# A change to a kernel

A Trainium2 kernel in Tile for eight cores. Each change is traced through the code before it is run; then its result is given, and at the end why.

## The inputs

From the reference program:

~~~python
D_MODEL = 1024
BATCH = 1
SEQ = 1024
DEPTH = 1
GDN_HEADS = 8
GDN_DK = 128
GDN_DV = 128
GDN_CONV = 4
GDN_CHUNK = 64
MLA_HEADS = 8
MLA_Q_RANK = 384
MLA_KV_RANK = 256
MLA_NOPE = 128
MLA_ROPE = 64
MLA_V = 128
ROPE_THETA = 10000.0
Q_BLOCK = 128
D_FF = 2816
FFN_CONV = 3
EPS = 1e-6
SPLIT_SIZES = (
    3 * GDN_HEADS * GDN_DK if GDN_DK == GDN_DV else 2 * GDN_HEADS * GDN_DK + GDN_HEADS * GDN_DV,
    GDN_HEADS * GDN_DV,
    GDN_HEADS,
    GDN_HEADS,
    MLA_Q_RANK,
    MLA_KV_RANK,
    MLA_ROPE,
    D_MODEL,
    D_MODEL,
)
D_IN = sum(SPLIT_SIZES)
kernel_name = "hybrid_gdn_mla_convffn_block"
_drawn_inputs = setup_float32
def setup_float32(seed: int = 0) -> dict:
    key = jax.random.key(0)
    ks = jax.random.split(key, 24)
    L, D = DEPTH, D_MODEL
    nrm = lambda k, shape, fan: jax.random.normal(k, shape, jnp.float32) * (fan ** -0.5)
    gain = lambda k, n: 1.0 + 0.05 * jax.random.normal(k, (L, n), jnp.float32)
    a_log = jnp.log(jax.random.uniform(ks[3], (L, GDN_HEADS), jnp.float32, 1.0, 16.0))
    dt = jnp.exp(jax.random.uniform(ks[4], (L, GDN_HEADS), jnp.float32, math.log(1e-3), math.log(1e-1)))
    dt_bias = dt + jnp.log(-jnp.expm1(-dt))
    return {
        "x": jax.random.normal(ks[0], (BATCH, SEQ, D), jnp.float32),
        "norm_mix_g": gain(ks[1], D),
        "w_in": nrm(ks[2], (L, D, D_IN), D),
        "conv_qkv_w": nrm(ks[5], (L, GDN_CONV, SPLIT_SIZES[0]), GDN_CONV),
        "gdn_a_log": a_log,
        "gdn_dt_bias": dt_bias,
        "gdn_norm_g": gain(ks[6], GDN_DV),
        "mla_q_norm_g": gain(ks[7], MLA_Q_RANK),
        "w_uq": nrm(ks[8], (L, MLA_Q_RANK, MLA_HEADS * (MLA_NOPE + MLA_ROPE)), MLA_Q_RANK),
        "mla_kv_norm_g": gain(ks[9], MLA_KV_RANK),
        "w_ukv": nrm(ks[10], (L, MLA_KV_RANK, MLA_HEADS * (MLA_NOPE + MLA_V)), MLA_KV_RANK),
        "w_o_gdn": nrm(ks[11], (L, GDN_HEADS * GDN_DV, D), GDN_HEADS * GDN_DV),
        "w_o_mla": nrm(ks[12], (L, MLA_HEADS * MLA_V, D), MLA_HEADS * MLA_V),
        "w_out": nrm(ks[13], (L, D, D), D),
        "norm_ffn_g": gain(ks[14], D),
        "w_up": nrm(ks[15], (L, D, 2 * D_FF), D),
        "conv_ffn_w": nrm(ks[16], (L, FFN_CONV, 2 * D_FF), FFN_CONV),
        "w_down": nrm(ks[17], (L, D_FF, D), D_FF),
        "norm_final_g": 1.0 + 0.05 * jax.random.normal(ks[18], (D,), jnp.float32),
    }
def setup_float32(seed=0):
    import zlib
    import numpy as np
    out = dict(_drawn_inputs(seed))
    spreads = {}
    factors = {'gdn_norm_g': 14.728, 'mla_q_norm_g': 8.0, 'mla_kv_norm_g': 8.0, 'norm_ffn_g': 5.809}
    for name, (base, spread) in spreads.items():
        noise = np.random.default_rng([zlib.crc32(name.encode()), seed]).standard_normal(out[name].shape)
        drawn = base * np.exp(spread * noise) if base else spread * noise
        out[name] = __import__('jax').numpy.asarray(drawn.astype(out[name].dtype))
    for name, factor in factors.items():
        out[name] = (out[name] * factor).astype(out[name].dtype)
    return out
def setup_inputs():
    return {k: jnp.asarray(v).astype(jnp.bfloat16) for k, v in setup_float32(0).items()}
~~~

## The kernel

This version passes the check below. Parts that the changes do not touch are left out, as marked.

~~~python
from contextlib import ExitStack
import numpy as np
import ml_dtypes
from concourse import mybir
import concourse.bass as bass
BF = mybir.dt.bfloat16
F = mybir.dt.float32
H = mybir.dt.float16
A = mybir.AluOpType
ACT = mybir.ActivationFunctionType
AX = mybir.AxisListType
GROUPS = [list(range(8))]
ALL = ("core_a", "core_b", "hbm")
NEG = -1.0e30
# ... lines 15 to 21 left out
def _tables():
    p = np.arange(128)
    J, I = p[:, None], p[None, :]
    ident = (J == I).astype(np.float32)
    mask_u = np.where(J > I, NEG, 0.0)
# ... lines 27 to 40 left out
    tri = (J <= I).astype(np.float32)
    return cb, rows, tri
def kernel(tc, ins, outs):
    nc = tc.nc
    pid = nc.partition_id()
# ... lines 46 to 48 left out
    tri_d = nc.inline_tensor(tri_np, name="tri_tab")
    x = ins["x"][0]
    w_in = ins["w_in"][0]
    SC = float((128 + 64) ** -0.5)
    with tc.sbuf_pool(name="cst", bufs=1) as C, tc.sbuf_pool(name="ring", bufs=6) as WR, \
            tc.sbuf_pool(name="wk", bufs=1) as W, \
            tc.sbuf_pool(name="sm", bufs=4) as SM, \
            tc.psum_pool(name="psa", bufs=2) as PA, tc.psum_pool(name="psb", bufs=4) as PB:
        phase0 = ExitStack()
# ... lines 58 to 64 stand in the diff
            n = 512 if dt == F else 1024
            return PB.tile([128, n], dt, name="psb", tag="psb")
        def bc(ap, n):
            return ap.unsqueeze(2).to_broadcast([ap.shape[0], ap.shape[1], n])
        def bm(ap, n):
            return ap.unsqueeze(1).to_broadcast([ap.shape[0], n, ap.shape[1]])
        def v3(ap, n=128):
            return ap.rearrange("p (a b) -> p a b", b=n)
        def nosync(inst, other):
            tc.add_manual_dep(inst.ins, other.ins.name, mybir.DependencyInfo(
                mybir.DependencyClass.NoSync, mybir.DependencyReason.DATA), reason="issue order")
        def sync_on(inst, other):
            tc.add_manual_dep(inst.ins, other.ins.name, mybir.DependencyInfo(
                mybir.DependencyClass.Sync, mybir.DependencyReason.DATA), reason="after")
        nc.scalar.preload_act_table_set("natural_log_exp_and_others")
        cb = C.tile([128, cb_np.shape[1]], BF, name="cb")
        NR = 8 + 8 + 3 + 2 + 1 + 12
        rowp = C.tile([NR, 128], BF, name="rowp")
        rowf = C.tile([44, 3, 128], BF, name="rowf")
# ... lines 84 to 109 stand in the diff
        nc.sync.dma_start(out=cb[:, 128:], in_=cb_d[:, 128:])
        wuq = W.tile([128, 3, 192], BF, name="wuq")
        nc.sync.dma_start(out=wuq[:], in_=ins["w_uq"][0].rearrange("(k p) c -> p k c", p=128))
# ... lines 113 to 120 stand in the diff
        def ring2(name, src):
            hs = []
            for i in range(2):
                t_ = ring(name + str(i))
# ... lines 125 to 133 stand in the diff
        mask_u = cb[:, 128:256]
        mask_q = cb[:, 256:384]
        lev = [cb[:, 384 + l * 128:512 + l * 128] for l in range(7)]
        rope = cb[:, 384 + 896:384 + 896 + 1024]
        onesb = C.tile([128, 128], BF, name="onesb")
        nc.gpsimd.memset(onesb[:], 1.0)
# ... lines 140 to 147 left out
        lnops = []
        def newton(out, in_, scale, eps):
# ... lines 150 to 154 left out
            nc.vector.tensor_scalar(y[:].bitcast(mybir.dt.int32), v[:].bitcast(mybir.dt.int32), -0.5, 1597463007.0, A.mult, A.add)
            for i in range(2):
                nc.vector.scalar_tensor_tensor(t[:], y[:], -0.5, y[:], A.mult, A.mult)
                nc.vector.tensor_tensor(t[:], t[:], v[:], A.mult)
                nc.vector.scalar_tensor_tensor(out if i == 1 else y[:], t[:], 1.5, y[:], A.add, A.mult)
        pcol_ps = psb(BF)
        nc.tensor.transpose(pcol_ps[:, 0:NR], rowp[:], ident[0:NR, 0:NR])
# ... lines 162 to 164 left out
        g_gdn = pcol[:, 21:22]
        ssx = C.tile([128, 4], F, name="ssx")
        nc.gpsimd.memset(ssx[:], 1.0)
# ... lines 168 to 174 stand in the diff
        newton(rx1[:], ssx[:, 0:1], 1.0 / 1024, 1e-6)
# ... lines 176 to 186 stand in the diff
        nc.gpsimd.memset(hT[:, :, 0:2], 0.0)
        hTo = W.tile([128, 8, 130], H, name="hTo")
        for m0 in (0, 3, 6):
            nm_ = min(3, 8 - m0)
            ps = psb()
            for m in range(nm_):
                k = m0 + m
                nc.tensor.matmul(ps[:, m * 130:m * 130 + 2], xh[:, k * 128:(k + 1) * 128], dgh[:], start=True, stop=True)
                nc.tensor.matmul(ps[:, m * 130 + 2:(m + 1) * 130], xo[:, k * 128:(k + 1) * 128], dgx[:, 8], start=True, stop=True)
            nc.vector.tensor_tensor(hTo[:, m0:m0 + nm_], v3(ps[:, 0:nm_ * 130], 130), bc(g_mix[:, m0:m0 + nm_], 130), A.mult)
        diag = P1.tile([128, 12, 128], BF, name="diag")
# ... lines 198 to 213 left out
        for n in range(8):
            for k in range(8):
                nc.tensor.matmul(pab[:, n * 16:(n + 1) * 16], hT[:, k, 2 + n * 128:130 + n * 128], wc[:, k, 0:16], start=k == 0, stop=k == 7)
        ab = C.tile([128, 8, 16], F, name="ab")
        nc.vector.tensor_copy(ab[:], v3(pab[:, 0:128], 16))
        abh = C.tile([128, 2, 8], F, name="abh")
        nc.vector.tensor_copy(abh[:, 0].unsqueeze(2), ab[:, :, bass.ds(pid, 1)])
        nc.vector.tensor_copy(abh[:, 1].unsqueeze(2), ab[:, :, bass.ds(pid + 8, 1)])
        pq = psb()
        pkv = psb()
        for k in range(8):
            nc.tensor.matmul(pq[:, 0:384], hTo[:, k, 2:130], wc[:, k, 16:400], start=k == 0, stop=k == 7)
        for k in range(8):
# ... lines 227 to 237 stand in the diff
        x1, x2 = pkv[:, 256:288], pkv[:, 288:320]
        cosn, sinn = rtab[:, 0:32], rtab[:, 32:64]
        nc.vector.tensor_tensor(kp[:, 0], x1, cosn, A.mult)
# ... lines 241 to 243 left out
        for d in range(2):
            nc.vector.tensor_tensor(cn[:, 640 + 64 * d:672 + 64 * d], kp[:, 0], kp[:, 1], A.subtract)
            nc.vector.tensor_tensor(cn[:, 672 + 64 * d:704 + 64 * d], kp[:, 2], kp[:, 3], A.add)
        pt = psb(H)
        for j in range(6):
            nc.tensor.transpose(pt[:, j * 128:(j + 1) * 128], cn[:, j * 128:(j + 1) * 128], identh)
        cmy = W.tile([128, 768], H, name="cmy")
        nc.vector.tensor_tensor(v3(cmy[:, 0:640]), v3(pt[:, 0:640]), bc(pcol[:, 16:21], 128), A.mult)
        nc.vector.tensor_copy(cmy[:, 640:768], pt[:, 640:768])
        cT = W.tile([128, 8, 768], H, name="cT")
# ... lines 254 to 259 stand in the diff
        nc.scalar.activation(ea[:], hdf[:, 0:1], ACT.Exp)
        xa = C.tile([128, 4, 8], F, name="xa")
        nc.vector.tensor_scalar(xa[:, 0], abh[:, 0], hdf[:, 1:2], None, A.add)
        nc.vector.tensor_scalar(xa[:, 1], xa[:, 0], -1.0, None, A.mult)
        nc.vector.tensor_tensor(xa[:, 1], xa[:, 0], xa[:, 1], A.max)
        nc.scalar.activation(xa[:, 2], xa[:, 1], ACT.Exp, scale=-1.0)
        lnops.append(nc.scalar.activation(xa[:, 2], xa[:, 2], ACT.Ln, bias=1.0))
        nc.vector.tensor_scalar(xa[:, 3], xa[:, 0], 0.0, None, A.max)
        nc.vector.tensor_tensor(xa[:, 3], xa[:, 3], xa[:, 2], A.add)
        glog = C.tile([128, 8], F, name="glog")
        nc.vector.tensor_scalar(glog[:], xa[:, 3], ea[:], -1.0, A.mult, A.mult)
        trig = E.tile([128, 8, 128], F, name="trig")
        nc.vector.tensor_tensor(trig[:], bm(tri[:], 8), bc(glog[:], 128), A.mult)
# ... lines 273 to 283 left out
        for g in range(2):
            nc.tensor.matmul(v3(pG[:, g * 512:(g + 1) * 512]), ident, bm(mask_u, 4), start=False, stop=True, skip_group_check=True)
        gl = C.tile([128, 8], F, name="gl")
        nc.vector.tensor_copy(gl[:].unsqueeze(2), v3(pG[:])[:, :, 127:128])
        dT = E.tile([128, 1024], BF, name="dT")
        for n in range(8):
            nc.scalar.activation(dT[:, n * 128:(n + 1) * 128], pG[:, n * 128:(n + 1) * 128], ACT.Exp, bias=ngc[:, n:n + 1])
        egl = C.tile([128, 8], F, name="egl")
        nc.scalar.activation(egl[:], gl[:], ACT.Exp)
        ecol = C.tile([128, 8], F, name="ecol")
        nc.scalar.activation(ecol[:], gcol[:], ACT.Exp)
        dcol = C.tile([128, 8], F, name="dcol")
        nc.vector.tensor_tensor(dcol[:], gl[:], gcol[:], A.subtract)
# ... lines 297 to 303 stand in the diff
                ps = psb()
                for k in range(8):
                    nc.tensor.matmul(ps[:], wq[:, c, k], hT[:, k, 2 + g * 512:2 + (g + 1) * 512], start=k == 0, stop=k == 7)
                if g == 0:
                    nc.scalar.activation(zp[:, 3 + g * 512:3 + (g + 1) * 512], ps[:], ACT.Copy)
                else:
                    nc.vector.tensor_copy(zp[:, 3 + g * 512:3 + (g + 1) * 512], ps[:])
            pc = psa()
            for g in range(2):
                for j in range(4):
                    nc.tensor.matmul(pc[:, g * 512:(g + 1) * 512], diag[:, 4 * c + j], zp[:, g * 512 + j:g * 512 + j + 512], start=j == 0, stop=j == 3)
            th = P1.tile([128, 1024], BF, name="th", tag="th", bufs=2)
# ... lines 316 to 322 stand in the diff
                ti = nc.scalar.activation(beta[:], abh[:, 1], ACT.Tanh, scale=0.5)
# ... lines 324 to 349 stand in the diff
            nc.tensor.transpose(pk[:, n * 128:(n + 1) * 128], k2T[:, n * 128:(n + 1) * 128], ident)
        pss_ = psb()
        for n in range(8):
# ... lines 353 to 377 stand in the diff
            for n in range(4 * g, 4 * g + 4):
# ... lines 379 to 385 stand in the diff
        T = [None, None]
        TT = [None, None]
        for g in range(2):
# ... lines 389 to 397 stand in the diff
                Uo.append(Uo_(l + 1))
            for g in range(2):
                ps = psb()
                for n in range(4):
# ... lines 402 to 408 stand in the diff
                    nc.tensor.matmul(p1[:], ident, T[g][:], start=True, stop=False)
# ... lines 410 to 430 stand in the diff
        for n in range(8):
            nc.tensor.transpose(pv[:, n * 128:(n + 1) * 128], v2T[:, n * 128:(n + 1) * 128], ident)
        hb = C.tile([128, 8], F, name="hb")
        nc.vector.tensor_scalar(hb[:], beta[:], 0.5, None, A.mult)
        nc.vector.tensor_tensor(vbk[:, :, 0:128], v3(pv[:]), bc(hb[:], 128), A.mult)
        for g in range(2):
            ps = psb()
            for n in range(4 * g, 4 * g + 4):
# ... lines 439 to 445 stand in the diff
            nc.tensor.matmul(pqs[:, n:n + 1], qsq[:, n * 128:(n + 1) * 128], onesb[:, 0:1], start=True, stop=True)
        qs = C.tile([128, 8], F, name="qs")
        nc.vector.tensor_copy(qs[:], pqs[:, 0:8])
        uw = S2.tile([128, 8, 256], BF, name="uw")
        PMT = S2.tile([128, 8, 256], BF, name="PMT")
        for n2 in range(4):
            ps = psb()
            for i in range(2):
                n = 2 * n2 + i
                nc.tensor.matmul(ps[:, i * 256:(i + 1) * 256], TT[n // 4][:, (n % 4) * 128:(n % 4 + 1) * 128], vbk[:, n], start=True, stop=True)
            dst = uw[:, 2 * n2:2 * n2 + 2].rearrange("p a b -> p (a b)")
            if n2 % 2:
                nc.scalar.activation(dst, ps[:], ACT.Copy)
# ... lines 459 to 470 left out
        S = [None]
# ... lines 472 to 476 left out
            sn = S2.tile([128, 128], BF, name="S", tag="S", bufs=8)
# ... lines 478 to 480 left out
        so_b = W.tile([128, 8, 130], H, name="so_b")
        for so in (so_a, so_b):
            nc.gpsimd.memset(so[:, 0, 0:2], 0.0)
        for g in range(2):
# ... lines 485 to 496 left out
            nc.vector.tensor_tensor(so_s[:], so_s[:], qs[:, 4 * g:4 * g + 4], A.add)
            ro = SM.tile([128, 4], F, name="ro")
            newton(ro[:], so_s[:], 1.0 / 128, 5.12e-10)
            pot = psb(H)
            on_ = S2.tile([128, 512], H, name="on_", tag="on_", bufs=1)
            for n in range(4):
                nc.vector.tensor_scalar(on_[:, n * 128:(n + 1) * 128], og[:, n * 128:(n + 1) * 128], ro[:, n:n + 1], None, A.mult)
                nc.tensor.transpose(pot[:, n * 128:(n + 1) * 128], on_[:, n * 128:(n + 1) * 128], identh)
            nc.vector.tensor_scalar(so_a[:, 4 * g:4 * g + 4, 2:130], v3(pot[:, 0:512]), hg[:], None, A.mult)
        nc.vector.tensor_copy(so_a[:, 1:8, 0:2], so_a[:, 0:7, 128:130])
        cfw = C.tile([128, 3, 44], F, name="cfw")
        for j in range(3):
            pf = psb(BF)
# ... lines 510 to 517 stand in the diff
                nm_ = min(6, 8 - m0)
                for m in range(nm_):
                    o_ = (m // 3) * 512 + (m % 3) * 130
                    for k in range(8):
                        nc.tensor.matmul(ps[:, o_:o_ + 130], w_br[b](k, (m0 + m) * 128, (m0 + m + 1) * 128), hTo[:, k], start=k == 0, stop=k == 7)
                for b_ in range((nm_ + 2) // 3):
                    w_ = min(3, nm_ - 3 * b_)
                    ti = nc.scalar.activation(sg[:, m0 + 3 * b_:m0 + 3 * b_ + w_], v3(ps[:, b_ * 512:b_ * 512 + w_ * 130], 130), ACT.Tanh, scale=0.5)
# ... lines 526 to 532 stand in the diff
        nc.gpsimd.tensor_copy(wsw[:, :, 96:128], wuq[:, :, 128:160])
        qn = E.tile([128, 1024], H, name="qn")
        qp = E.tile([128, 1024], H, name="qp")
        kn = E.tile([128, 1024], H, name="kn")
        for nm, w_, r0, nj in (("kn", lambda j: wukv[:, j, 0:128], 3, 2), ("qn", lambda j: wuq[:, j, 0:128], 0, 3), ("qp", lambda j: wsw[:, j], 0, 3)):
            ps = psa()
# ... lines 539 to 562 stand in the diff
            isl = slice(i * 128, (i + 1) * 128)
            for c0 in range(0, nw, 512):
                c1 = min(nw, c0 + 512)
                last = c1 == nw
# ... lines 567 to 608 stand in the diff
            ao = W.tile([128, 8, 130], H, name=nm)
            with tc.collective(replica_groups=GROUPS, shared_outs=[ao[:]], sems=1) as cc:
# ... lines 611 to 616 stand in the diff
        C2 = phase.enter_context(tc.sbuf_pool(name="phc2", bufs=1, reuse_waits="tile"))
        S2 = phase.enter_context(tc.sbuf_pool(name="phc3", bufs=1, reuse_waits="tile"))
        wd = []
# ... lines 620 to 627 stand in the diff
                nm_ = min(3, 8 - m0)
                ps = psb()
                for m in range(nm_):
                    for h in range(8):
                        mm = nc.tensor.matmul(ps[:, m * 130:(m + 1) * 130], wt(h, (m0 + m) * 128, (m0 + m + 1) * 128), ao[:, h], start=h == 0, stop=h == 7)
                        if ph == 1 and first_ya is None:
                            first_ya = mm
                pv3 = v3(ps[:, 0:nm_ * 130], 130)
                if ph == 0:
                    nc.vector.tensor_tensor(yb[:, m0:m0 + nm_], pv3, sig[1][:, m0:m0 + nm_], A.mult)
                else:
                    tm = SM.tile([128, 3, 130], H, name="tm", bufs=2)
                    nc.vector.tensor_tensor(tm[:, 0:nm_], pv3, sig[0][:, m0:m0 + nm_], A.mult)
                    nc.vector.tensor_tensor(mT[:, m0:m0 + nm_], tm[:, 0:nm_], yb[:, m0:m0 + nm_], A.add)
        x2T = C1.tile([128, 8, 130], BF, name="x2T")
        x2g = C1.tile([128, 8, 130], BF, name="x2g")
        x2s = C1.tile([128, 8, 130], BF, name="x2s")
        pss = psb()
        for m0 in (0, 3, 6):
            nm_ = min(3, 8 - m0)
            ps = psb()
# ... lines 649 to 655 stand in the diff
            pv3 = v3(ps[:, 0:nm_ * 130], 130)
            nc.scalar.activation(x2s[:, m0:m0 + nm_], pv3, ACT.Square)
            nc.vector.tensor_copy(x2T[:, m0:m0 + nm_], pv3)
            for m in range(nm_):
                nc.scalar.activation(x2g[:, m0 + m], pv3[:, m], ACT.Copy, scale=g_ffn[:, m0 + m:m0 + m + 1])
        for k in range(8):
            nc.tensor.matmul(pss[:, 0:130], onesb[:], x2s[:, k], start=k == 0, stop=k == 7)
        r2 = C.tile([128, 130], H, name="r2")
        newton(r2[:], pss[:, 0:130], 1.0 / 1024, 1e-6)
        nc.vector.tensor_tensor(r2[:, 0:2], r2[:, 0:2], rtab[:, 64:66], A.mult)
        h2 = C1.tile([128, 8, 130], H, name="h2")
        nc.vector.tensor_tensor(h2[:], x2g[:], bm(r2[:], 8), A.mult)
# ... lines 668 to 678 stand in the diff
            wuv = wu[:].rearrange("p a b -> p (a b)")
# ... lines 680 to 686 stand in the diff
            for s_ in range(2):
                ps = psb()
                for m in range(2):
                    for k in range(8):
                        nc.tensor.matmul(ps[:, m * 130:(m + 1) * 130], ws[s_][:, k, m * 128:(m + 1) * 128], h2[:, k], start=k == 0, stop=k == 7)
                nc.scalar.activation(ub[:, s_], v3(ps[:, 0:260], 130), ACT.Copy)
                for m in range(2):
# ... lines 694 to 700 stand in the diff
            th = S2.tile([128, 2, 128], H, name="fth", tag="fth", bufs=2)
            nc.scalar.activation(th[:], t0[:, 0], ACT.Tanh, scale=0.5)
# ... lines 703 to 711 stand in the diff
                nc.tensor.matmul(pd[:, gs], gT[:, f], wd[f // 8][:, f % 8, gs], start=f == 0, stop=False)
# ... lines 713 to 727 stand in the diff
~~~

## The check

Each version is built for the chip and then run in the instruction-level simulator with its race detector on. The run must end, and the outputs must be finite and agree with the reference within bounds. A version can fail by a data race, a semaphore race, a deadlock, NaN or inf, wrong values, a read of memory that it has not written, or a refusal by the build. The simulator fills memory that was never written with NaN and refuses most reads of bytes that still belong to an earlier tile. Tile gives a tile its slot at its first write; tiles of one tag take their slots in the order in which the code first writes them, while other ready work may be reordered; a deadlock over slots is found when the kernel is built.

## Change 1, to the kernel above

~~~diff
--- before.py
+++ after.py
@@ -58,7 +58,10 @@
         E = phase0.enter_context(tc.sbuf_pool(name="early", bufs=1))
         phase = ExitStack()
         PX = phase.enter_context(tc.sbuf_pool(name="phx", bufs=1))
-        P1 = phase.enter_context(tc.sbuf_pool(name="pha", bufs=1))
+        phase1 = ExitStack()
+        P1 = phase1.enter_context(tc.sbuf_pool(name="pha", bufs=1))
+        def xs(name, dt=BF):
+            return PX.tile([128, 1024], dt, name=name, tag="xs", bufs=9)
         def psa(dt=F):
             return PA.tile([128, 1024], dt, name="psa", tag="psa")
         def psb(dt=F):
@@ -84,26 +87,26 @@
         hd = C.tile([128, 2], BF, name="hd")
         xo = W.tile([128, 1024], BF, name="xo")
         xh = W.tile([2, 1024], BF, name="xh")
-        xt = [PX.tile([128, 1024], BF, name="x%d" % t) for t in range(8)]
+        xt = [xs("x%d" % t) for t in range(8)]
+        rtab = C.tile([128, 66], F, name="rtab")
+        tri = C.tile([128, 128], F, name="tri")
         nc.sync.dma_start(out=xo[:], in_=x[bass.ds(pid * 128, 128), :])
         nc.sync.dma_start(out=xh[:], in_=x[bass.ds(((pid + 7) % 8) * 128 + 126, 2), :])
         nc.sync.dma_start(out=cb[:, 0:128], in_=cb_d[:, 0:128])
         for a0, a1, nm in ((0, 8, "norm_mix_g"), (8, 16, "norm_ffn_g"), (16, 19, "mla_q_norm_g"), (19, 21, "mla_kv_norm_g"), (21, 22, "gdn_norm_g")):
             nc.scalar.dma_start(out=rowp[a0:a1, :], in_=ins[nm][0].rearrange("(k p) -> k p", p=128))
+        nc.scalar.dma_start(out=hd[:, 0:1], in_=ins["gdn_a_log"][:, :].to_broadcast([128, 1]))
+        nc.scalar.dma_start(out=hd[:, 1:2], in_=ins["gdn_dt_bias"][:, :].to_broadcast([128, 1]))
+        for c in range(3):
+            nc.sync.dma_start(out=rowp[22 + 4 * c:26 + 4 * c, :],
+                              in_=ins["conv_qkv_w"][0][:, bass.ds(pid * 128 + c * 1024, 128)])
         for t in range(8):
             nc.sync.dma_start(out=xt[t][:], in_=x[t * 128:(t + 1) * 128, :])
-            if t == 1:
-                for c in range(3):
-                    nc.sync.dma_start(out=rowp[22 + 4 * c:26 + 4 * c, :],
-                                      in_=ins["conv_qkv_w"][0][:, bass.ds(pid * 128 + c * 1024, 128)])
-        wc = PX.tile([128, 8, 720], BF, name="wc")
-        nc.sync.dma_start(out=wc[:], in_=w_in[:, 4096:4816].rearrange("(k p) c -> p k c", p=128))
-        rtab = C.tile([128, 66], F, name="rtab")
+        wct = PX.tile([128, 8, 768], BF, name="wct", tag="wcs", bufs=1)
+        wc = wct[:, :, 0:720]
+        nc.sync.dma_start(out=wc, in_=w_in[:, 4096:4816].rearrange("(k p) c -> p k c", p=128))
+        nc.sync.dma_start(out=tri[:], in_=tri_d[:, :])
         nc.sync.dma_start(out=rtab[:], in_=rows_d[bass.ds(pid * 128, 128), :])
-        tri = C.tile([128, 128], F, name="tri")
-        nc.sync.dma_start(out=tri[:], in_=tri_d[:, :])
-        nc.sync.dma_start(out=hd[:, 0:1], in_=ins["gdn_a_log"][:, :].to_broadcast([128, 1]))
-        nc.sync.dma_start(out=hd[:, 1:2], in_=ins["gdn_dt_bias"][:, :].to_broadcast([128, 1]))
         wq = P1.tile([128, 4, 8, 128], BF, name="wq")
         for c in (1, 0, 2, 3):
             nc.sync.dma_start(out=wq[:, c], in_=w_in[:, bass.ds(pid * 128 + c * 1024, 128)].rearrange("(k p) c -> p k c", p=128))
@@ -113,8 +116,6 @@
         wukv = W.tile([128, 2, 256], BF, name="wukv")
         nc.sync.dma_start(out=wukv[:], in_=ins["w_ukv"][0].rearrange("(k p) c -> p k c", p=128))
         nc.sync.dma_start(out=rowf[:], in_=ins["conv_ffn_w"][0].rearrange("j (t p) -> t j p", p=128))
-        gfin = W.tile([128, 1024], BF, name="gfin")
-        nc.sync.dma_start(out=gfin[:], in_=ins["norm_final_g"][:].unsqueeze(0).to_broadcast([128, 1024]))
         ringdma = {}
         def ring(name):
             return WR.tile([128, 4, 1024], BF, name=name, tag="ring")
@@ -125,9 +126,11 @@
                 ringdma[name + str(i)] = nc.sync.dma_start(out=t_[:], in_=src[i * 512:(i + 1) * 512, :].rearrange("(k p) c -> p k c", p=128))
                 hs.append(t_)
             return lambda k, c0, c1: hs[k // 4][:, k % 4, c0:c1]
-        w_br = [ring2("wbr%d" % b, w_in[:, 4816 + b * 1024:4816 + (b + 1) * 1024]) for b in range(2)]
-        w_sq = [ring2(nm, ins[nm][0]) for nm in ("w_o_mla", "w_o_gdn", "w_out")]
-        w_ob, w_oa, w_ou = w_sq
+        w_br = [None, None]
+        w_br[1] = ring2("wbr1", w_in[:, 4816 + 1024:4816 + 2048])
+        w_br[0] = ring2("wbr0", w_in[:, 4816:4816 + 1024])
+        w_ob = ring2("w_o_mla", ins["w_o_mla"][0])
+        w_oa = ring2("w_o_gdn", ins["w_o_gdn"][0])
         ident = cb[:, 0:128]
         identh = C.tile([128, 128], H, name="identh")
         nc.vector.tensor_copy(identh[:], ident)
@@ -168,7 +171,7 @@
         rx2 = C.tile([128, 2], F, name="rx2")
         rx1 = C.tile([128, 1], F, name="rx1")
         rx = C.tile([128, 8, 1], F, name="rx")
-        junk = PX.tile([128, 1024], BF, name="junk", tag="junk", bufs=2)
+        junk = xs("junk")
         nc.scalar.activation(junk[:, 0:512], xo[:, 0:512], ACT.Square, accum_out=ssx[:, 0:1])
         nc.vector.scalar_tensor_tensor(junk[:, 512:1024], xo[:, 512:1024], 1.0, xo[:, 512:1024], A.mult, A.mult, accum_out=ssx[:, 1:2])
         nc.vector.tensor_tensor(ssx[:, 0:1], ssx[:, 0:1], ssx[:, 1:2], A.add)
@@ -176,11 +179,11 @@
         with tc.collective(replica_groups=GROUPS, shared_outs=[rx[:]], sems=1) as cc:
             inc = cc.remote_dma_broadcast_einops(rx[:], rx1[:], remote_sem=cc.sems[0], repeat="R p f -> S p R f")
             cc.wait_inc(cc.sems[0], inc, acquire=[rx[:]])
-        junk = PX.tile([128, 1024], BF, name="junk", tag="junk", bufs=2)
+        junk = xs("junk")
         nc.scalar.activation(junk[0:2, :], xh[:], ACT.Square, accum_out=ssx[0:2, 2:3])
         newton(rx2[0:2, 0:1], ssx[0:2, 2:3], 1.0 / 1024, 1e-6)
-        dgx = PX.tile([128, 9, 128], H, name="dgx")
-        dgh = PX.tile([2, 2], H, name="dgh")
+        dgx = P1.tile([128, 9, 128], H, name="dgx")
+        dgh = P1.tile([2, 2], H, name="dgh")
         nc.vector.tensor_scalar(dgx[:, 8], ident, rx1[:, 0:1], None, A.mult)
         nc.vector.tensor_scalar(dgh[:], ident[0:2, 0:2], rx2[0:2, 0:1], None, A.mult)
         hT = P1.tile([128, 8, 1026], H, name="hT")
@@ -227,11 +230,11 @@
             nc.tensor.matmul(pkv[:, 0:320], hTo[:, k, 2:130], wc[:, k, 400:720], start=k == 0, stop=k == 7)
         ssc = C.tile([128, 2], F, name="ssc")
         rc = C.tile([128, 2], F, name="rc")
-        jc = PX.tile([128, 1024], BF, name="junk", tag="junk", bufs=2)
+        jc = xs("junk")
         nc.scalar.activation(jc[:, 0:384], pq[:, 0:384], ACT.Square, scale=float(384.0 ** -0.5), accum_out=ssc[:, 0:1])
         nc.scalar.activation(jc[:, 384:640], pkv[:, 0:256], ACT.Square, scale=1.0 / 16, accum_out=ssc[:, 1:2])
         newton(rc[:], ssc[:], 1.0, 1e-6)
-        cn = W.tile([128, 768], H, name="cn")
+        cn = xs("cn", H)
         nc.vector.tensor_scalar(cn[:, 0:384], pq[:, 0:384], rc[:, 0:1], None, A.mult)
         nc.vector.tensor_scalar(cn[:, 384:640], pkv[:, 0:256], rc[:, 1:2], None, A.mult)
         kp = C.tile([128, 4, 32], F, name="kp")
@@ -254,6 +257,11 @@
         with tc.collective(replica_groups=GROUPS, shared_outs=[cT[:]], sems=1) as cc:
             inc = cc.remote_dma_broadcast_einops(cT[:], cmy[:], remote_sem=cc.sems[0], repeat="R p f -> S p R f")
             cc.wait_inc(cc.sems[0], inc, acquire=[cT[:]])
+        probe = C.tile([128, 1], H, name="probe")
+        probe_i = nc.gpsimd.tensor_copy(probe[:], cT[:, 0, 0:1])
+        for wn in ("wbr0", "w_o_mla", "w_o_gdn"):
+            for i in range(2):
+                sync_on(ringdma[wn + str(i)], probe_i)
         hdf = C.tile([128, 2], F, name="hdf")
         nc.vector.tensor_copy(hdf[:], hd[:])
         ea = C.tile([128, 1], F, name="ea")
@@ -297,7 +305,7 @@
         nc.scalar.activation(dcol[:], dcol[:], ACT.Exp)
         act3 = {}
         beta = C.tile([128, 8], F, name="beta")
-        for c, nm in ((1, "k"), (0, "q"), (2, "v")):
+        def project(c, nm):
             zp = P1.tile([128, 1028], BF, name="zp" + nm, tag="zp", bufs=2)
             nc.gpsimd.memset(zp[:, 0:3], 0.0)
             for g in range(2):
@@ -316,7 +324,7 @@
             ti = nc.scalar.activation(th[:], pc[:], ACT.Tanh, scale=0.5)
             for l_ in lnops:
                 nosync(ti, l_)
-            s2 = W.tile([128, 1024], BF, name="act_" + nm)
+            s2 = W.tile([128, 1040], BF, name="act_" + nm, tag="wa", bufs=4)[:, 0:1024]
             nc.vector.scalar_tensor_tensor(s2[:], th[:], 1.0, pc[:], A.add, A.mult)
             act3[nm] = s2
             if nm == "k":
@@ -324,26 +332,9 @@
                 for l_ in lnops:
                     nosync(ti, l_)
                 nc.vector.tensor_scalar(beta[:], beta[:], 0.5, 0.5, A.mult, A.add)
-        k2T, q2T, v2T = act3["k"], act3["q"], act3["v"]
-        gg = W.tile([128, 1024], H, name="gg")
-        hg = C.tile([128, 1], F, name="hg")
-        nc.vector.tensor_scalar(hg[:], g_gdn, 0.5, None, A.mult)
-        for g in range(2):
-            ps = psb()
-            for n in range(4):
-                for k in range(8):
-                    nc.tensor.matmul(ps[:, n * 128:(n + 1) * 128], hT[:, k, 2 + g * 512 + n * 128:130 + g * 512 + n * 128], wq[:, 3, k], start=k == 0, stop=k == 7)
-            th = P1.tile([128, 512], H, name="thg", tag="thg", bufs=1)
-            ti = nc.scalar.activation(th[:], ps[:], ACT.Tanh, scale=0.5)
-            for l_ in lnops:
-                nosync(ti, l_)
-            nc.vector.scalar_tensor_tensor(gg[:, g * 512:(g + 1) * 512], th[:], 1.0, ps[:], A.add, A.mult)
-        phase.close()
-        B1 = phase.enter_context(tc.sbuf_pool(name="phb1", bufs=1, reuse_waits="tile"))
-        S2 = phase.enter_context(tc.sbuf_pool(name="phb2", bufs=1, reuse_waits="tile"))
-        def s2k(name, dt=BF):
-            return S2.tile([128, 1024], dt, name=name)
-        ksq = B1.tile([128, 1024], BF, name="ksq")
+        project(1, "k")
+        k2T = act3["k"]
+        ksq = xs("ksq")
         nc.scalar.activation(ksq[:], k2T[:], ACT.Square)
         pk = psb(BF)
         for n in range(8):
@@ -353,25 +344,25 @@
             nc.tensor.matmul(pss_[:, n:n + 1], ksq[:, n * 128:(n + 1) * 128], onesb[:, 0:1], start=True, stop=True)
         rk = C.tile([128, 8], F, name="rk")
         newton(rk[:], pss_[:, 0:8], 1.0, 4e-6)
-        kt = B1.tile([128, 1024], BF, name="kt")
+        kt = xs("kt")
         nc.scalar.activation(kt[:], pk[:], ACT.Copy)
         rkb = C.tile([128, 3, 8], F, name="rkb")
         nc.vector.tensor_tensor(rkb[:, 0], rk[:], beta[:], A.mult)
         nc.vector.tensor_scalar(rkb[:, 1], rkb[:, 0], -1.0, None, A.mult)
         nc.vector.tensor_tensor(rkb[:, 1], rkb[:, 1], ecol[:], A.mult)
         nc.vector.tensor_tensor(rkb[:, 2], rk[:], dcol[:], A.mult)
-        kb = B1.tile([128, 1024], BF, name="kb")
+        kb = xs("kb")
         for n in range(8):
             nc.vector.tensor_scalar(kb[:, n * 128:(n + 1) * 128], kt[:, n * 128:(n + 1) * 128], rkb[:, 0, n:n + 1], None, A.mult)
         pkb = psb(BF)
         for n in range(8):
             nc.tensor.transpose(pkb[:, n * 128:(n + 1) * 128], kb[:, n * 128:(n + 1) * 128], ident)
-        kbT = B1.tile([128, 1024], BF, name="kbT")
+        kbT = xs("kbT")
         nc.scalar.activation(kbT[:], pkb[:], ACT.Copy)
-        drk = B1.tile([128, 1024], BF, name="drk")
+        drk = xs("drk")
         for n in range(8):
             nc.vector.tensor_scalar(drk[:, n * 128:(n + 1) * 128], dT[:, n * 128:(n + 1) * 128], rk[:, n:n + 1], None, A.mult)
-        U = B1.tile([128, 1024], BF, name="U")
+        U = xs("U")
         for g in range(2):
             ps = psb()
             gs = slice(g * 512, (g + 1) * 512)
@@ -379,7 +370,7 @@
                 nc.tensor.matmul(ps[:, (n % 4) * 128:(n % 4 + 1) * 128], k2T[:, n * 128:(n + 1) * 128], kbT[:, n * 128:(n + 1) * 128], start=True, stop=True)
             nc.vector.tensor_tensor(U[:, gs], ps[:], drk[:, gs], A.mult)
         def Uo_(l):
-            uo = B1.tile([128, 1024], BF, name="Uo", tag="Uo", bufs=3)
+            uo = xs("Uo")
             (nc.vector if l < 2 else nc.gpsimd).tensor_tensor(v3(uo[:]), v3(U[:]), bm(lev[l], 8), A.mult)
             return uo
         Uo = [Uo_(0), Uo_(1)]
@@ -389,9 +380,9 @@
             ps = psb()
             for n in range(4 * g, 4 * g + 4):
                 nc.tensor.matmul(ps[:, (n % 4) * 128:(n % 4 + 1) * 128], Uo[0][:, n * 128:(n + 1) * 128], ident, start=True, stop=True)
-            T[g] = B1.tile([128, 512], BF, name="T", tag="T", bufs=4)
+            T[g] = PX.tile([128, 512], BF, name="T", tag="T", bufs=4)
             nc.vector.tensor_tensor(v3(T[g][:]), bm(ident, 4), v3(ps[:]), A.subtract)
-            TT[g] = B1.tile([128, 512], BF, name="TT", tag="TT", bufs=4)
+            TT[g] = PX.tile([128, 512], BF, name="TT", tag="TT", bufs=4)
             nc.vector.tensor_tensor(v3(TT[g][:]), bm(ident, 4), v3(Uo[0][:, g * 512:(g + 1) * 512]), A.subtract)
         for l in range(1, 7):
             if l < 6:
@@ -402,7 +393,7 @@
                     sl = slice(n * 128, (n + 1) * 128)
                     sg_ = slice(g * 512 + n * 128, g * 512 + (n + 1) * 128)
                     nc.tensor.matmul(ps[:, sl], Uo[l][:, sg_], T[g][:, sl], start=True, stop=True)
-                X = B1.tile([128, 512], BF, name="X", tag="X", bufs=4)
+                X = PX.tile([128, 512], BF, name="X", tag="X", bufs=3)
                 nc.scalar.activation(X[:], ps[:], ACT.Copy, scale=-1.0)
                 if l < 6:
                     p1 = psb()
@@ -410,21 +401,38 @@
                     for n in range(4):
                         sl = slice(n * 128, (n + 1) * 128)
                         nc.tensor.matmul(p1[:, sl], TT[g][:, sl], X[:, sl], start=False, stop=n == 3)
-                    Tn = B1.tile([128, 512], BF, name="T", tag="T", bufs=4)
+                    Tn = PX.tile([128, 512], BF, name="T", tag="T", bufs=4)
                     nc.scalar.activation(Tn[:], p1[:], ACT.Copy)
                     T[g] = Tn
                 p2 = psb()
                 for n in range(4):
                     sl = slice(n * 128, (n + 1) * 128)
                     nc.tensor.matmul(p2[:, sl], X[:, sl], TT[g][:, sl], start=True, stop=True)
-                TTn = B1.tile([128, 512], BF, name="TT", tag="TT", bufs=4)
+                TTn = PX.tile([128, 512], BF, name="TT", tag="TT", bufs=4)
                 nc.vector.tensor_tensor(TTn[:], TT[g][:], p2[:], A.add)
                 TT[g] = TTn
-        kda = S2.tile([128, 8, 256], BF, name="kda")
-        vbk = B1.tile([128, 8, 256], BF, name="vbk")
+        project(0, "q")
+        project(2, "v")
+        q2T, v2T = act3["q"], act3["v"]
+        gg = W.tile([128, 1040], H, name="gg", tag="wa", bufs=4)[:, 0:1024]
+        hg = C.tile([128, 1], F, name="hg")
+        nc.vector.tensor_scalar(hg[:], g_gdn, 0.5, None, A.mult)
+        for g in range(2):
+            ps = psb()
+            for n in range(4):
+                for k in range(8):
+                    nc.tensor.matmul(ps[:, n * 128:(n + 1) * 128], hT[:, k, 2 + g * 512 + n * 128:130 + g * 512 + n * 128], wq[:, 3, k], start=k == 0, stop=k == 7)
+            th = P1.tile([128, 512], H, name="thg", tag="thg", bufs=1)
+            ti = nc.scalar.activation(th[:], ps[:], ACT.Tanh, scale=0.5)
+            for l_ in lnops:
+                nosync(ti, l_)
+            nc.vector.scalar_tensor_tensor(gg[:, g * 512:(g + 1) * 512], th[:], 1.0, ps[:], A.add, A.mult)
+        phase1.close()
+        S2 = phase1.enter_context(tc.sbuf_pool(name="phb", bufs=1, reuse_waits="tile"))
+        rht = PX.tile([128, 8, 768], BF, name="rht", tag="wcs", bufs=1)
+        vbk, kda, dq = rht[:, :, 0:256], rht[:, :, 256:512], rht[:, :, 512:768]
         nc.gpsimd.tensor_tensor(vbk[:, :, 128:256], v3(kt[:]), bc(rkb[:, 1], 128), A.mult)
         nc.gpsimd.tensor_tensor(kda[:, :, 0:128], v3(kt[:]), bc(rkb[:, 2], 128), A.mult)
-        dq = B1.tile([128, 8, 256], BF, name="dq")
         for n in range(8):
             nc.gpsimd.tensor_scalar(dq[:, n, 0:128], ident, egl[:, n:n + 1], None, A.mult)
         pv = psb(BF)
@@ -439,7 +447,7 @@
                 nc.tensor.matmul(ps[:, (n % 4) * 128:(n % 4 + 1) * 128], k2T[:, n * 128:(n + 1) * 128], q2T[:, n * 128:(n + 1) * 128], start=True, stop=True)
             nc.vector.tensor_tensor(kda[:, 4 * g:4 * g + 4, 128:256], v3(ps[:]), v3(drk[:, g * 512:(g + 1) * 512]), A.mult)
         nc.vector.tensor_tensor(dq[:, :, 128:256], v3(q2T[:]), v3(egr[:]), A.mult)
-        qsq = B1.tile([128, 1024], BF, name="qsq", tag="sq2", bufs=1)
+        qsq = xs("qsq")
         nc.scalar.activation(qsq[:], q2T[:], ACT.Square, scale=0.128)
         pqs = psb()
         for n in range(8):
@@ -510,8 +518,8 @@
             nc.tensor.transpose(pf[:, 0:44], rowf[:, j], ident[0:44, 0:44])
             nc.vector.tensor_copy(cfw[:, j, 0:22], pf[:, 0:22])
             nc.vector.tensor_scalar(cfw[:, j, 22:44], pf[:, 22:44], 0.5, None, A.mult)
-        sig = []
-        for b in range(2):
+        sig = {}
+        def branch(b):
             sg = W.tile([128, 8, 130], H, name="sig%d" % b)
             for m0 in (0, 6):
                 ps = psa()
@@ -526,7 +534,8 @@
                     for l_ in lnops:
                         nosync(ti, l_)
             nc.gpsimd.tensor_scalar(sg[:], sg[:], 0.5, 0.5, A.mult, A.add)
-            sig.append(sg)
+            sig[b] = sg
+        branch(1)
         wsw = E.tile([128, 3, 128], BF, name="wsw")
         nc.gpsimd.tensor_copy(wsw[:, :, 0:64], wuq[:, :, 128:192])
         nc.gpsimd.tensor_scalar(wsw[:, :, 64:96], wuq[:, :, 160:192], -1.0, None, A.mult)
@@ -539,24 +548,23 @@
             for g in range(2):
                 for j in range(nj):
                     mm = nc.tensor.matmul(v3(ps[:, g * 512:(g + 1) * 512]), w_(j), cT[:, 4 * g:4 * g + 4, (r0 + j) * 128:(r0 + j + 1) * 128], start=j == 0, stop=j == nj - 1)
-            if nm == "kn":
-                for wn in ("w_o_mla", "w_o_gdn", "w_out"):
-                    for i in range(2):
-                        sync_on(ringdma[wn + str(i)], mm)
             if nm == "qp":
                 nc.vector.tensor_tensor(qp[:], ps[:], rope, A.mult)
             else:
                 nc.scalar.activation((kn if nm == "kn" else qn)[:], ps[:], ACT.Copy)
-        vv = E.tile([128, 8, 129], BF, name="vv")
-        nc.gpsimd.memset(vv[:, :, 128:129], 1.0)
+        vv = E.tile([128, 8, 128], BF, name="vv")
         ps = psa()
         for n in range(8):
             for j in range(2):
                 nc.tensor.matmul(ps[:, n * 128:(n + 1) * 128], cT[:, n, (3 + j) * 128:(4 + j) * 128], wukv[:, j, 128:256], start=j == 0, stop=j == 1)
-        nc.scalar.activation(vv[:, :, 0:128], v3(ps[:]), ACT.Copy)
-        mx = C.tile([128, 8], F, name="mx")
-        nmx = C.tile([128, 8], BF, name="nmx")
-        dm = E.tile([128, 1024], BF, name="dm")
+        nc.scalar.activation(vv[:], v3(ps[:]), ACT.Copy)
+        wout = []
+        for k in range(8):
+            t_ = xs("wout%d" % k)
+            nc.sync.dma_start(out=t_[:], in_=ins["w_out"][0][k * 128:(k + 1) * 128, :])
+            wout.append(t_)
+        mx = C.tile([128, 8, 4], F, name="mx")
+        pob = None
         for i in range(8):
             nw = (i + 1) * 128
             ps = psa()
@@ -567,42 +575,31 @@
                 nc.tensor.matmul(ps[:, c0:c1], qn[:, isl], kn[:, c0:c1], start=True, stop=False)
                 nc.tensor.matmul(v3(ps[:, c0:c1]), qp[:, isl], cT[:, c0 // 128:c1 // 128, 640:768], start=False, stop=not last)
             nc.tensor.matmul(ps[:, isl], ident, mask_q, start=False, stop=True)
-            nc.vector.tensor_reduce(mx[:, i:i + 1], ps[:, 0:nw], AX.X, A.max)
-            nc.vector.tensor_scalar(nmx[:, i:i + 1], mx[:, i:i + 1], -1.0, None, A.mult)
-            nc.vector.tensor_scalar(dm[:, isl], ident, nmx[:, i:i + 1], None, A.mult)
-        Pt = []
-        for j in range(8):
-            ps = psa()
-            q0 = j * 128
-            for c0 in (0, 512):
-                a0, a1 = max(q0, c0), c0 + 512
-                if a0 >= a1:
-                    continue
-                nc.tensor.matmul(ps[:, a0:a1], kn[:, q0:q0 + 128], qn[:, a0:a1], start=True, stop=False)
-                nc.tensor.matmul(ps[:, a0:a1], cT[:, j, 640:768], qp[:, a0:a1], start=False, stop=False)
-                if a0 == q0:
-                    nc.tensor.matmul(ps[:, q0:q0 + 128], ident, mask_u, start=False, stop=False)
-                nc.tensor.matmul(ps[:, a0:a1], onesb[:], dm[:, a0:a1], start=False, stop=True)
-            pt_ = S2.tile([128, 1024 - q0], BF, name="Pt%d" % j)
-            nc.scalar.activation(pt_[:], ps[:, q0:1024], ACT.Exp, scale=SC)
-            Pt.append(pt_)
-        for g in range(2):
-            ps = psa()
-            for i in range(4 * g, 4 * g + 4):
-                o_ = (i % 4) // 2 * 512 + (i % 2) * 129
-                for j in range(i + 1):
-                    nc.tensor.matmul(ps[:, o_:o_ + 129], Pt[j][:, (i - j) * 128:(i - j + 1) * 128], vv[:, j], start=j == 0, stop=j == i)
-            rs_ = SM.tile([128, 4, 1], F, name="rs_", bufs=2)
-            on = S2.tile([128, 4, 128], H, name="on", tag="on", bufs=2)
-            for b_ in range(2):
-                pb3 = v3(ps[:, b_ * 512:b_ * 512 + 258], 129)
-                nc.vector.reciprocal(rs_[:, 2 * b_:2 * b_ + 2], pb3[:, :, 128:129])
-                nc.vector.tensor_tensor(on[:, 2 * b_:2 * b_ + 2], pb3[:, :, 0:128], rs_[:, 2 * b_:2 * b_ + 2].to_broadcast([128, 2, 128]), A.mult)
-            pob = psb(H)
-            for i in range(4):
-                nc.tensor.transpose(pob[:, i * 128:(i + 1) * 128], on[:, i], identh)
-            nc.scalar.activation(so_b[:, 4 * g:4 * g + 4, 2:130], v3(pob[:, 0:512]), ACT.Copy)
+            nc.vector.tensor_reduce(mx[:, i, 0:1], ps[:, 0:nw], AX.X, A.max)
+            nc.vector.tensor_scalar(mx[:, i, 1:2], mx[:, i, 0:1], -SC, None, A.mult)
+            pi = S2.tile([128, 1024], BF, name="pi", tag="pi", bufs=2)
+            nc.scalar.activation(pi[:, 0:nw], ps[:, 0:nw], ACT.Exp, scale=SC, bias=mx[:, i, 1:2], accum_out=mx[:, i, 2:3])
+            nc.vector.reciprocal(mx[:, i, 3:4], mx[:, i, 2:3])
+            dgr = S2.tile([128, 128], H, name="dgr", tag="dgr", bufs=2)
+            nc.vector.tensor_scalar(dgr[:], ident, mx[:, i, 3:4], None, A.mult)
+            pT = S2.tile([128, 1024], BF, name="pT", tag="pT", bufs=2)
+            for c0 in range(0, nw, 512):
+                c1 = min(nw, c0 + 512)
+                pp = psb()
+                for j in range(c0 // 128, c1 // 128):
+                    nc.tensor.matmul(pp[:, j * 128 - c0:(j + 1) * 128 - c0], pi[:, j * 128:(j + 1) * 128], dgr[:], start=True, stop=True)
+                if c0 == 0:
+                    nc.scalar.activation(pT[:, c0:c1], pp[:, 0:c1 - c0], ACT.Copy)
+                else:
+                    nc.vector.tensor_copy(pT[:, c0:c1], pp[:, 0:c1 - c0])
+            if i % 4 == 0:
+                pob = psb()
+            for j in range(i + 1):
+                nc.tensor.matmul(pob[:, (i % 4) * 128:(i % 4 + 1) * 128], vv[:, j], pT[:, j * 128:(j + 1) * 128], start=j == 0, stop=j == i)
+            if i % 4 == 3:
+                nc.scalar.activation(so_b[:, i - 3:i + 1, 2:130], v3(pob[:]), ACT.Copy)
         nc.vector.tensor_copy(so_b[:, 1:8, 0:2], so_b[:, 0:7, 128:130])
+        branch(0)
         rec = []
         waits = []
         for so, nm in ((so_b, "ao_b"), (so_a, "ao_a")):
@@ -611,6 +608,7 @@
                 inc = cc.remote_dma_broadcast_einops(ao[:], so[:], remote_sem=cc.sems[0], rearrange="R p S f -> S p R f")
                 cc.wait_inc(cc.sems[0], inc, acquire=[ao[:]])
             rec.append(ao)
+        phase1.close()
         phase.close()
         phase0.close()
         C1 = phase.enter_context(tc.sbuf_pool(name="phc1", bufs=1, reuse_waits="tile"))
@@ -620,8 +618,9 @@
         for gi in range(3):
             n = min(8, 22 - gi * 8)
             wd.append((C2 if gi < 2 else S2).tile([128, n, 1024], BF, name="wd%d" % gi))
-        mT = W.tile([128, 8, 130], H, name="mT")
-        yb = W.tile([128, 8, 130], H, name="yb")
+        gfin = C2.tile([128, 1024], BF, name="gfin")
+        mT = W.tile([128, 1040], H, name="mT", tag="wa", bufs=4)[:].rearrange("p (a b) -> p a b", b=130)
+        yb = W.tile([128, 1040], H, name="yb", tag="wa", bufs=4)[:].rearrange("p (a b) -> p a b", b=130)
         first_ya = None
         for ph, (wt, ao) in enumerate(((w_ob, rec[0]), (w_oa, rec[1]))):
             for m0 in (0, 3, 6):
@@ -649,7 +648,7 @@
             for m in range(nm_):
                 k = m0 + m
                 for h in range(8):
-                    nc.tensor.matmul(ps[:, m * 130:(m + 1) * 130], w_ou(h, k * 128, (k + 1) * 128), mT[:, h], start=h == 0, stop=h == 7)
+                    nc.tensor.matmul(ps[:, m * 130:(m + 1) * 130], wout[h][:, k * 128:(k + 1) * 128], mT[:, h], start=h == 0, stop=h == 7)
                     if h == 0:
                         nc.tensor.matmul(ps[:, m * 130:m * 130 + 2], xh[:, k * 128:(k + 1) * 128], ident[0:2, 0:2], start=False, stop=False)
                         nc.tensor.matmul(ps[:, m * 130 + 2:(m + 1) * 130], xo[:, k * 128:(k + 1) * 128], ident, start=False, stop=False)
@@ -668,11 +667,6 @@
         gT = C1.tile([128, 22, 128], H, name="gT")
         pd = psa()
         wup = ins["w_up"][0]
-        for gi in range(3):
-            n = min(8, 22 - gi * 8)
-            ld = (nc.sync.dma_start(out=wd[gi][:], in_=ins["w_down"][0][gi * 1024:gi * 1024 + n * 128, :].rearrange("(k p) c -> p k c", p=128)))
-            if gi == 2:
-                sync_on(ld, first_ya)
         for gi in range(11):
             f0 = gi * 2
             wu = ring("wu%d" % gi)
@@ -680,7 +674,7 @@
             ws = [wuv[:, 2048 * s_:2048 * (s_ + 1)].rearrange("p (k c) -> p k c", k=8) for s_ in range(2)]
             for s_ in range(2):
                 nc.sync.dma_start(out=ws[s_], in_=wup[:, 2816 * s_ + f0 * 128:2816 * s_ + (f0 + 2) * 128].rearrange("(k p) c -> p k c", p=128))
-            ub = C1.tile([128, 2, 2, 130], H, name="ub", tag="ub", bufs=3)
+            ub = S2.tile([128, 2, 2, 130], H, name="ub", tag="ub", bufs=3)
             t0 = S2.tile([128, 2, 2, 128], H, name="t0", tag="t0", bufs=2)
             t1 = S2.tile([128, 2, 2, 128], H, name="t1", tag="t1", bufs=2)
             t2 = S2.tile([128, 2, 2, 128], H, name="t2", tag="t2", bufs=2)
@@ -694,7 +688,7 @@
                     ft = f0 + m + 22 * s_
                     nc.scalar.activation(t2[:, s_, m], ps[:, m * 130 + 2:(m + 1) * 130], ACT.Copy, scale=cfw[:, 2, ft:ft + 1])
                     nc.vector.tensor_scalar(t0[:, s_, m], ub[:, s_, m, 0:128], cfw[:, 0, ft:ft + 1], None, A.mult)
-                    nc.vector.tensor_scalar(t1[:, s_, m], ub[:, s_, m, 1:129], cfw[:, 1, ft:ft + 1], None, A.mult)
+                    nc.gpsimd.tensor_scalar(t1[:, s_, m], ub[:, s_, m, 1:129], cfw[:, 1, ft:ft + 1], None, A.mult)
             fl = lambda ap: ap.rearrange("p a b c -> p (a b c)")
             nc.vector.tensor_tensor(fl(t0[:]), fl(t0[:]), fl(t1[:]), A.add)
             nc.vector.tensor_tensor(fl(t0[:]), fl(t0[:]), fl(t2[:]), A.add)
@@ -703,9 +697,19 @@
             sl_ = S2.tile([128, 2, 128], H, name="fsl", tag="fsl", bufs=2)
             nc.vector.scalar_tensor_tensor(sl_[:], th[:], 1.0, t0[:, 0], A.add, A.mult)
             nc.vector.tensor_tensor(gT[:, f0:f0 + 2], sl_[:], t0[:, 1], A.mult)
+        for gi in range(3):
+            n = min(8, 22 - gi * 8)
+            ld = (nc.sync.dma_start(out=wd[gi][:], in_=ins["w_down"][0][gi * 1024:gi * 1024 + n * 128, :].rearrange("(k p) c -> p k c", p=128)))
+            sync_on(ld, first_ya)
+        nc.sync.dma_start(out=gfin[:], in_=ins["norm_final_g"][:].unsqueeze(0).to_broadcast([128, 1024]))
         ssf = C.tile([128, 2], F, name="ssf")
+        rf = C.tile([128, 1], F, name="rf")
         jf = C1.tile([128, 1024], BF, name="jf")
-        fo = S2.tile([128, 1024], BF, name="fo")
+        fo0 = S2.tile([128, 512], BF, name="fo0")
+        fo1 = S2.tile([128, 514], BF, name="fo1")
+        all0 = S2.tile([128, 8, 512], BF, name="all0")
+        all1 = S2.tile([128, 8, 514], BF, name="all1")
+        out3 = outs[0][0].rearrange("(r p) f -> p r f", p=128)
         for g in range(2):
             gs = slice(g * 512, (g + 1) * 512)
             for f in range(22):
@@ -713,15 +717,20 @@
             for e in range(4 * g, 4 * g + 4):
                 nc.tensor.matmul(pd[:, e * 128:(e + 1) * 128], x2T[:, e, 2:130], ident, start=False, stop=e % 4 == 3)
             nc.scalar.activation(jf[:, gs], pd[:, gs], ACT.Square, accum_out=ssf[:, g:g + 1])
+            if g == 0:
+                nc.vector.tensor_tensor(fo0[:], pd[:, gs], gfin[:, gs], A.mult)
+                with tc.collective(replica_groups=GROUPS, shared_outs=[all0[:]], sems=1) as cc:
+                    inc = cc.remote_dma_broadcast_einops(all0[:], fo0[:], remote_sem=cc.sems[0], repeat="R p f -> S p R f")
+                    cc.wait_inc(cc.sems[0], inc, acquire=[all0[:]])
         nc.vector.tensor_tensor(ssf[:, 0:1], ssf[:, 0:1], ssf[:, 1:2], A.add)
-        rf = C.tile([128, 1], F, name="rf")
         newton(rf[:], ssf[:, 0:1], 1.0 / 1024, 1e-6)
-        for g in range(2):
-            gs = slice(g * 512, (g + 1) * 512)
-            nc.vector.scalar_tensor_tensor(fo[:, gs], pd[:, gs], rf[:], gfin[:, gs], A.mult, A.mult)
-        ring_out = S2.tile([128, 8, 1024], BF, name="allo")
-        with tc.collective(replica_groups=GROUPS, shared_outs=[ring_out[:]], sems=1) as cc:
-            inc = cc.remote_dma_broadcast_einops(ring_out[:], fo[:], remote_sem=cc.sems[0], repeat="R p f -> S p R f")
-            cc.wait_inc(cc.sems[0], inc, acquire=[ring_out[:]])
-        nc.sync.dma_start(out=outs[0][0].rearrange("(r p) f -> p r f", p=128), in_=ring_out[:])
+        nc.vector.tensor_copy(fo1[:, 512:514].bitcast(F), rf[:])
+        nc.vector.scalar_tensor_tensor(fo1[:, 0:512], pd[:, 512:1024], rf[:], gfin[:, 512:1024], A.mult, A.mult)
+        with tc.collective(replica_groups=GROUPS, shared_outs=[all1[:]], sems=1) as cc:
+            inc = cc.remote_dma_broadcast_einops(all1[:], fo1[:], remote_sem=cc.sems[0], repeat="R p f -> S p R f")
+            cc.wait_inc(cc.sems[0], inc, acquire=[all1[:]])
+        nc.sync.dma_start(out=out3[:, :, 512:1024], in_=all1[:, :, 0:512])
+        for r in range(8):
+            nc.vector.tensor_scalar(all0[:, r], all0[:, r], all1[:, r, 512:514].bitcast(F), None, A.mult)
+        nc.sync.dma_start(out=out3[:, :, 0:512], in_=all0[:])
         phase.close()
~~~

### Trace

1. Hunks in order, without judgement.
- Pools: `phase1` now holds `P1`. `xs()` gives 2048 B tiles in `PX`, tag `xs`, 9 slots.
- Loads: the `xt` tiles use `xs`; `hd` moves to the scalar queue. `wct` (tag `wcs`, 1 slot) backs `wc`, and `gfin` leaves `W`.
- Ring (6 slots): the order is wbr1, wbr0, w_o_mla, w_o_gdn; `w_out` leaves it.
- `junk`, `jc` and `cn` use `xs`; `dgx` and `dgh` go to `P1`.
- `probe` reads `cT`, and six ring loads wait on it.
- `project(c, nm)`: k comes first, q and v after the inverse. `act_*`, `gg`, `mT` and `yb` share tag `wa` (4 slots).
- Delta-rule tiles use `xs`; T, TT and X use `PX`, with X at 3 slots. `rht` replaces `vbk`, `kda`, `dq`.
- `branch(1)` and `branch(0)` are split. Attention becomes row-wise softmax with `pi`, `dgr`, `pT`, `pob`. `wout` is eight `xs` tiles.
- Tail: `ub` goes to `S2`, `t1` to GpSimd, wd loads move after the up loop, and the output goes out in two broadcasts with `rf` packed in `fo1`.

2. Can the `xs` slots block? x0..x7 fill eight and `junk` is the ninth. The second `junk` needs only the first one's release, and `jc` follows it. `cn` needs an `xs` slot; the x tiles are freed by the hT matmuls, which need `rx` and not `cn`. Later the long holders are `kt`, `drk` and `U`, leaving six for the Uo tiles, each freed by its two matmul groups (Uo(0) by the `TT` subtracts too). `qsq` follows, then eight `wout` tiles. `kt` is freed by the `vbk` and `kda` products, `drk` by `kda`, `U` by Uo(6). Nine slots hold wout and `qsq` together. A slot comes from a free pool, so `kt` does not stall a fixed rotation. This closes.

3. Ring: wbr1, wbr0 and w_o_mla take six slots. w_o_gdn waits for `branch(1)`, which needs wbr1 and `hTo`, neither behind w_o_gdn. `wn + str(i)` gives "wbr00", the key that `ring2` stores. `probe_i` needs only the arrived `cT`, and `cT` needs no gated load. wu0 and wu1 wait for `branch(0)`, whose weights load after the probe. No cycle.

4. `wa`: k, q, v, gg fill four slots. First writes next are `yb` (ph 0), then `mT` (ph 1); all four earlier tiles are read out before `so_a` is broadcast. 1040 two-byte elements hold 8 × 130. `sig` is a dictionary, and both entries are filled before their reads.

5. `rht` is [128, 8, 768], like `wct`; the `wc` reads end at `pkv`. Its six 128-column strips are written by vbk (vector 0:128, gpsimd 128:256), kda (gpsimd, vector) and dq (gpsimd, vector). All precede the printed read in the uw matmul. The consumers of `kda` and `dq` are left out.

6. Inverse: T and TT keep four slots. X is read by the p1 and p2 groups of its own trip, so three slots suffice. `beta` is written inside `project(1, "k")`, before `rkb` reads it.

7. Attention, i=0: nw=128, the mask closes the group, `mx[:,0,1]` = -SC·max, and Exp gives `pi`, with its row sum in `mx[:,0,2]`. The matmul `pi` against `dgr` gives P[q,k]/sum[q] as [k,q]. `vv[:, j]` against it gives [v,q], the layout the old transposes gave. i=4: nw=640, chunks 512 and 128; five `vv` matmuls fill `pob` columns 0:128. i=7: nw=1024, two full chunks, columns 384:512, then the copy to `so_b[:, 4:8]`. Only 0:nw of `pi` and `pT` is read, and it is written.

8. Does a later `start=True` in `pob` spoil an earlier strip? The Trainium skill's PSUM page says the flag clears bits over the bank and not data; each strip is finished before the next begins. `pob` holds one of four `psb` slots, leaving three for `pp`.

9. Space: W loses 15936 − 8320 = 7616 B. E loses `dm` (2048) and about 32 B from `vv`. PX goes from 34308 to 41984 and P1 gains 2308, so +9984 B. `C` grows by about 100 B. The net growth is about 0.4 KB at the phase-1 peak. In the last phase C1+C2+S2 is about 92.9 KB against 90.8 KB, with W smaller.

10. `wout` lives in `PX`, yet `phase.close()` comes before `wout[h][:, k * 128:(k + 1) * 128]` is read. Are its bytes overwritten first? C1 (x2T, x2g, x2s, h2, gT, jf) is 16000 B. It starts where E started; the visible E tiles already total 15104 B (trig, dT, wsw, qn, qp, kn, vv), and `egr` lies in left-out lines. The xs region starts after E, so the last-phase tiles over it should be mainly `wd0` and `wd1`. Their loads are traced after the up loop, hence after the `wout` reads. A tile's release depends on all its accessors, and C2 has `reuse_waits="tile"`. The `wd` loads therefore wait for the x2 matmuls, and those wait for no `wd`. Nothing printed shows the builder refusing a read of a tile whose pool is closed, so a risk remains without a shown failure.

11. `nc.gpsimd.tensor_scalar(t1...)` takes SBUF `ub` and SBUF `cfw`, which is legal because no PSUM is touched.

12. Output: `fo0` = pd·gfin for half 0. `fo1` carries half 1 scaled, plus `rf` in columns 512:514. The fp32 view starts at byte 1024 locally and r·1028+1024 in `all1`, a multiple of 4 for r=0..7. `all0[:, r]` is multiplied by rank r's `rf` after both acquires. The output store takes 0:512 of `all1`, so packed bits never reach the output. The extra bf16 rounding of half 0 is one more step of about 2^-9. Could the low half of `rf` look like a bf16 NaN on the way? A same-dtype DMA moves bytes and the only arithmetic read is through the fp32 view, so no computed value is NaN.

13. PSUM at the tail: ACT Square and the `fo0` product both read bank 0 of `pd`. Tile serialises a same-bank pair of engines, and the g=1 matmuls write the other bank. `all0` and `all1` have separate semaphores and buffers.

14. No certain fault was found. The riskiest access is the late `wout` read after `phase.close()`; it closes on the `wd` loads being traced after it and waiting for its release. Second is the packed `rf`, closed by the `bitcast(F)` read. A pass is forecast, with the closed-pool read as the main doubt.

Verdict before the run: it passes the check (chance of passing: 64 in 100).

### Result

The version produced NaN or inf.

~~~text
concourse.bass_interp.WorkerFailure: Worker process crashed during simulation: 2 (exit code 1), 6 (exit code 1), 7 (exit code 1), 8 (exit code 1)
Worker 2 raised bass_rust.NonfiniteError: fo1_2751 has 1 nan elements, 0.0015199416342412452%
(The other workers' errors are in this exception's `raised`, and on stderr.)
~~~

## Trying a fix

Worker 2's message names `fo1`, one NaN, 0.0015199416342412452%. That share is 1/65792, and 65792 is 128 × 514, so all of `fo1` was judged as bf16. Columns 512:514 hold the raw bits of fp32 `rf`, written by `nc.vector.tensor_copy(fo1[:, 512:514].bitcast(F), rf[:])`. The upper half is an ordinary bf16, but the lower half is arbitrary mantissa bits. About one such pattern in 256 has an all-ones exponent, about half a bad row per core's 128, which fits four crashed workers of eight. Step 12 asked this and wrongly dismissed it, though the check judges bf16 elements. The repair here sends genuine bf16 numbers. A rounded `rf` plus its residual keeps the single broadcast and nearly all the precision. No other printed transfer packs fp32 bits this way.

~~~diff
--- before.py
+++ after.py
@@ -725,5 +725,6 @@
         nc.vector.tensor_tensor(ssf[:, 0:1], ssf[:, 0:1], ssf[:, 1:2], A.add)
         newton(rf[:], ssf[:, 0:1], 1.0 / 1024, 1e-6)
-        nc.vector.tensor_copy(fo1[:, 512:514].bitcast(F), rf[:])
+        nc.vector.tensor_copy(fo1[:, 512:513], rf[:])
+        nc.vector.tensor_tensor(fo1[:, 513:514], rf[:], fo1[:, 512:513], A.subtract)
         nc.vector.scalar_tensor_tensor(fo1[:, 0:512], pd[:, 512:1024], rf[:], gfin[:, 512:1024], A.mult, A.mult)
         with tc.collective(replica_groups=GROUPS, shared_outs=[all1[:]], sems=1) as cc:
@@ -731,6 +732,8 @@
             cc.wait_inc(cc.sems[0], inc, acquire=[all1[:]])
         nc.sync.dma_start(out=out3[:, :, 512:1024], in_=all1[:, :, 0:512])
+        rfa = S2.tile([128, 8, 1], F, name="rfa")
+        nc.vector.tensor_tensor(rfa[:], all1[:, :, 512:513], all1[:, :, 513:514], A.add)
         for r in range(8):
-            nc.vector.tensor_scalar(all0[:, r], all0[:, r], all1[:, r, 512:514].bitcast(F), None, A.mult)
+            nc.vector.tensor_scalar(all0[:, r], all0[:, r], rfa[:, r], None, A.mult)
         nc.sync.dma_start(out=out3[:, :, 0:512], in_=all0[:])
         phase.close()
~~~

Both packed columns become finite bf16 numbers, since `rf` is finite and its residual is smaller. Their fp32 sum restores about 16 significant bits, finer than the bf16 output. The sum reads `all1` and therefore waits for its acquire. `rfa` adds 32 B to `S2` in the last phase, which step 9's figures leave below the earlier peak. The remaining doubt is a race or an error bound that the crash hid in the final broadcast and store. Chance of passing: 82 in 100.

The patched version passed the check.

The run confirms that column pairs of ordinary bf16 numbers pass the check, with both broadcasts kept; the patched version was not run on a chip. The patch removes the non-finite bf16 patterns that the check found. It only quiets the check, since the packed bits were read back through the fp32 view and no arithmetic used them as bf16. It also gives up the low bits of `rf`: "nearly all the precision" is too strong, for about 16 of 24 significant bits are kept. Step 9 does not show `rfa` "below the earlier peak", since it states no total for that peak.

## Why change 1 failed

The message shows what decides here: a tile that is not an output is scanned too, here as bf16. It does not name the instruction; the bf16 read of `fo1[:]` by the broadcast is likely.

Before the change `rf` stayed on its core as an fp32 scalar, and only its bf16 products in `fo` were sent, so no bf16 tile held raw fp32 bits.

On a chip (not run) only the checker objects: both DMA ends are bf16, the DMA page ties casting to differing dtypes, and the bits are used only through the fp32 view.

The trace in hindsight. Step 12 closed its own question with "no computed value is NaN", which assumed that the checker looks only at results of arithmetic. The stated check lists NaN or inf as a failure without limiting it to computed values, and `fo1` is declared `BF` and read whole as bf16 by `remote_dma_broadcast_einops(all1[:], fo1[:], ...)`.

The count was available beforehand: 8 × 128 = 1,024 scales, each with about a 1 in 256 chance, gives about four bad patterns, so a clean run had roughly a 2% chance if the low bits are evenly spread. Step 14 then ranked the packed `rf` second and let `bitcast(F)` close it, though that view governs only the final multiply.

Step 14's main doubt, the `wout` read after `phase.close()`, was no fault under the check: the patched version keeps those lines unchanged. The byte sums of steps 9 and 10 recount correctly.

To carry over. When a change packs fp32 bits into columns of a bf16 tile, check every access that sees those columns as bf16, a plain DMA included: under a checker that scans for non-finite values, the low half reads as NaN or inf about once in 256 evenly spread values.
